# A change to a kernel

A Trainium2 kernel in raw Bass. Each change is traced through the code before it is run; then its result is given, and at the end why.

## The inputs

From the reference program:

~~~python
D_MODEL = 1024
BATCH = 1
SEQ = 128
DEPTH = 2
DEC_BATCH = 1
DEC_SEQ = 512
PAST_LEN = 128
GRID_W = 64
HEAD_DIM = 64
FNET_GROUPS = 8
FNET_GROUP_DIM = 64
FNET_WIDTH = FNET_GROUPS * FNET_GROUP_DIM
CONV_WIDTH = 512
CONV_K = 31
ATTN_HEADS = 8
ATTN_KV_HEADS = 2
ATTN_GROUP = ATTN_HEADS // ATTN_KV_HEADS
ATTN_Q = ATTN_HEADS * HEAD_DIM
ATTN_KV = ATTN_KV_HEADS * HEAD_DIM
WIN_HEADS = 8
WIN_KV_HEADS = 2
WIN_GROUP = WIN_HEADS // WIN_KV_HEADS
WIN_Q = WIN_HEADS * HEAD_DIM
WIN_KV = WIN_KV_HEADS * HEAD_DIM
WINDOW = 128
Q_BLOCK = 128
ROPE_THETA = 10000.0
N_BRANCH = 4
IN_SIZES = (FNET_WIDTH, 2 * CONV_WIDTH, ATTN_Q, ATTN_KV, ATTN_KV, WIN_Q, WIN_KV, WIN_KV, N_BRANCH * D_MODEL)
IN_COLS = sum(IN_SIZES)
N_KEYS = 128
N_EXPERTS = N_KEYS * N_KEYS
PEER_HEADS = 8
PEER_QDIM = 256
PEER_HALF = PEER_QDIM // 2
PEER_TOPK = 16
PEER_CHUNK = 128
EPS = 1e-6
NEG_INF = -1e30
kernel_name = "hybrid_diffusion_prefix_peer_step"
~~~

The reference program's inputs, by name, type and shape:

~~~text
x_prompt: float32 [1, 128, 1024]
x_sample: float32 [1, 512, 1024]
cache_attn_k: float32 [1, 2, 128, 2, 64]
cache_attn_v: float32 [1, 2, 128, 2, 64]
cache_win_k: float32 [1, 2, 128, 2, 64]
cache_win_v: float32 [1, 2, 128, 2, 64]
c: float32 [1, 1024]
c_ctx: float32 [1024]
norm1_g: float32 [2, 1024]
norm2_g: float32 [2, 1024]
w_ada: float32 [2, 1024, 6144]
b_ada: float32 [2, 6144]
w_in: float32 [2, 1024, 7168]
b_gate: float32 [2, 4, 1024]
w_fourier_out: float32 [2, 512, 1024]
conv_dw: float32 [2, 31, 512]
conv_b: float32 [2, 512]
conv_ln_g: float32 [2, 512]
conv_ln_b: float32 [2, 512]
w_conv_out: float32 [2, 512, 1024]
q_norm_g: float32 [2, 64]
k_norm_g: float32 [2, 64]
w_attn_out: float32 [2, 512, 1024]
win_sink: float32 [2, 8]
w_win_out: float32 [2, 512, 1024]
w_out: float32 [2, 1024, 1024]
w_peer_q: float32 [2, 1024, 2048]
peer_subkeys: float32 [2, 2, 128, 128]
peer_u: float32 [2, 16384, 1024]
peer_v: float32 [2, 16384, 1024]
final_norm_g: float32 [1024]
~~~

## The kernel

This version passes the check below. Parts that the changes do not touch are left out, as marked.

~~~python
from contextlib import ExitStack
import numpy as np
import concourse.bass as bass
from concourse import mybir
F32 = mybir.dt.float32
I32 = mybir.dt.int32
U32 = mybir.dt.uint32
ALU = mybir.AluOpType
ACT = mybir.ActivationFunctionType
AX = mybir.AxisListType
P = 128
D = 1024
DEPTH = 2
KD = D // P
TILES = 5
# ... lines 16 to 18 left out
HEADS, KVH, HD = 8, 2, 64
GROUP = HEADS // KVH
# ... lines 21 to 30 left out
SLOTS = PH * TOPK
EPS = 1e-6
# ... lines 33 to 47 stand in the diff
WIDTH = tuple(len(c) * P for c in CHUNKS)
CHUNK = [c for c, tiles in enumerate(CHUNKS) for t in tiles]
PLACE = [tiles.index(t) * P for tiles in CHUNKS for t in tiles]
SPLIT = WIDTH[0]
# ... lines 52 to 79 left out
    homes, before, free, last = [], [], list(range(RING)), {}
# ... lines 81 to 85 left out
        last[s] = n
# ... lines 87 to 91 left out
PP = {}
_o = 0
for _n, _w in (("n1", KD), ("n2", KD), ("bada", 48), ("bg", 32), ("cw", CJ * TAPS), ("cb", CJ), ("lg", CJ), ("lb", CJ)):
    PP[_n] = (_o, _w)
    _o += _w
PPW = _o
class Sig:
    def __init__(self, sem, per, first):
        self.sem, self.per, self.first = sem, per, first
    def at(self, layer, n):
        return layer * self.per + (n + self.first)
# ... lines 103 to 117 left out
def program(nc, ws, cst, tabs, masks, ppd, cvec, rowd, fing, skd, kcd, vcd, tables, xin,
            y_out, nk_out):
    with ExitStack() as ctx:
        def sb(name, shape, dt=F32):
            return ctx.enter_context(nc.sbuf_tensor(name, shape, dt))
        def sig(name, per=1, first=0):
            return Sig(ctx.enter_context(nc.semaphore(name)), per, first)
        x = sb("x", [P, TILES, D])
        H = sb("H", [P, KD * TOK])
        hTc = [H[:, 0:KD * SPLIT].rearrange("p (k n) -> p k n", k=KD), H[:, KD * SPLIT:].rearrange("p (k n) -> p k n", k=KD)]
        A = sb("A", [P, 2560 + 1792 + 6400])
        Fin = A[:, 0:2560].rearrange("p (t n) -> p t n", t=TILES)
        V = A[:, 2560:4352].rearrange("p (b n) -> p b n", b=7)
        TM = A[:, 4352:10752].rearrange("p (t n) -> p t n", t=TILES)
        M = sb("M", [P, TILES * D])
# ... lines 133 to 139 left out
        mTc = [M[:, 0:KD * SPLIT].rearrange("p (k n) -> p k n", k=KD), M[:, KD * SPLIT:].rearrange("p (k n) -> p k n", k=KD)]
        h2 = M[:, :].rearrange("p (t n) -> p t n", t=TILES)
        B = sb("B", [P, 10240 + WS * SLOT_W])
        B1, B2, W = B[:, 0:16 * SPLIT], B[:, 16 * SPLIT:10240], B[:, 10240:]
        BRc = [b.rearrange("p (b j n) -> p b j n", b=4, j=CJ) for b in (B1, B2)]
        YC = B2[:, 3072:3072 + CJ * SPAN].rearrange("p (j n) -> p j n", j=CJ)
        def home(n):
            if n < BLOCKS:
                return W[:, n % WS * SLOT_W:(n % WS + 1) * SLOT_W]
            if n < AT_OP + AGAIN:
                return W[:, n % WS * MG_W:(n % WS + 1) * MG_W]
            return W[:, n % WS * SLOT_W:(n % WS + 1) * SLOT_W] if n % WS < 3 else B2[:, 0:SLOT_W]
        XS = [B[:, 0:1024], B[:, 1024:2048]]
# ... lines 153 to 159 stand in the diff
                W[:, 0:2048], W[:, 2048:4096], W[:, 4096:6144], B2[:, 0:2048], H[:, 2048:4096],
                B2[:, 2048:4096], B2[:, 4096:6144], R[:, 0:2048]]
# ... lines 162 to 171 left out
        QN = [T[:, 0:512], M[:, 4608:5120]]
# ... lines 173 to 178 left out
        acc = A[:, 8192:9216]
# ... lines 180 to 182 left out
        ident, onesD, BC, BSn = [cs[:, i, :] for i in range(4)]
        rope = sb("rope", [P, 2, 4, HD])
        io = sb("io", [P, 2 * TOPK + DEPTH])
        pp = sb("pp", [P, DEPTH, PPW])
        cT = sb("cT", [P, KD, 32])
        row = sb("row", [P, DEPTH, 2 * HD + HEADS])
        nsink = sb("nsink", [P, HEADS])
        skT = sb("skT", [P, 2, P])
        bgh = sb("bgh", [P, DEPTH, 32])
        adaT = sb("adaT", [P, 48, 2])
        aff = sb("aff", [P, 2, 4, KD])
        s1 = sb("s1", [P, 4 * TILES])
        s2 = sb("s2", [P, 2 * PH])
        sm = sb("sm", [P, 8, 2])
# ... lines 197 to 208 stand in the diff
        n_xs = sig("n_xs", 2 * TILES)
        n_tp = sig("n_tp", 2 * TILES)
# ... lines 211 to 214 left out
        qp_ps = sig("qp_ps", N_QP * (TILES - 1))
        qp_ev = sig("qp_ev", N_QP * TILES, 4)
# ... lines 217 to 244 left out
        a_pa = sig("a_pa", UNITS * TILES, 1)
# ... lines 246 to 252 stand in the diff
        mg_g = sig("mg_g", 2 * N_MG)
        mg_sg = sig("mg_sg", 2 * N_MG)
        mg_ev = sig("mg_ev", 2 * N_MG, 2)
        mg_m = sig("mg_m", 2 * KD)
# ... lines 257 to 281 left out
        block = ctx.enter_context(nc.Block())
        @block.sync
        def _(sp):
            for dst, src in ((x[:, :, :], xin.rearrange("(t p) n -> p t n", p=P)),
                             (cs[:, :, :], cst[:, 0:512].rearrange("p (c n) -> p c n", c=4)),
                             (rope[:, :, :, :], cst[:, 512:1024].rearrange("p (c t n) -> p c t n", c=2, t=4)),
                             (io[:, :], cst[:, 1024:1024 + 2 * TOPK + DEPTH]),
                             (pp[:, :, :], ppd.rearrange("p (l n) -> p l n", l=DEPTH)),
# ... lines 290 to 309 stand in the diff
                sp.dma_start(MK, masks[:, :]).then_inc(kv_in.sem, 16)
                sp.dma_start(kTa[:, :, 4 * P:5 * P], kcd[bass.ds(l * 2 * HD, HD), :]
                             .rearrange("p (v n) -> p v n", v=KVH)).then_inc(kv_in.sem, 16)
                sp.dma_start(kTw[:, :, 6 * P:7 * P], kcd[bass.ds(l * 2 * HD + HD, HD), :]
                             .rearrange("p (v n) -> p v n", v=KVH)).then_inc(kv_in.sem, 16)
                sp.dma_start(V[:, 6, :], vcd[bass.ds(l * P, P), :]).then_inc(kv_in.sem, 16)
                sp.wait_ge(kq_ok.sem, kq_ok.at(l, 1))
                for i, src in enumerate((TM[:, 0, 512:640], V[:, 0, 0:128], TM[:, 0, 1152:1280], V[:, 0, 128:256])):
                    sp.dma_start(nk_out[bass.ds((l + i * DEPTH) * P, P), :], src).then_inc(nk_done.sem, 16)
                for n in range(AT_MG, LOADS):
                    load(n)
            sp.wait_ge(layer_done.sem, DEPTH + 1)
            sp.dma_start(R[:, 0:D], fing.partition_broadcast(P)).then_inc(f_g.sem, 16)
            sp.wait_ge(f_y.sem, TILES)
            sp.dma_start(y_out.rearrange("(t p) n -> p t n", p=P), h2).then_inc(out_done.sem, 16)
            sp.wait_ge(out_done.sem, 16)
            sp.wait_ge(nk_done.sem, 64 * DEPTH)
        @block.gpsimd
        def _(pool):
            for l in range(0, DEPTH):
                pool.wait_ge(layer_done.sem, layer_done.at(l, 0))
                pool.memset(convh, 0.0)
                pool.memset(V[:, 5, :], 0.0).then_inc(pads.sem, 1)
# ... lines 333 to 344 left out
                for n in range(TILES * SLOTS):
# ... lines 346 to 354 left out
                    elif s == 5:
                        pool.wait_ge(ei_ok.sem, ei_ok.at(l, PH))
                    elif s == 6:
                        pool.wait_ge(ei_ok.sem, ei_ok.at(l, 2 * PH))
                    elif s == 7:
                        pool.wait_ge(pq_s.sem, pq_s.at(l, 2 * UNITS))
                    elif s >= 12:
# ... lines 362 to 365 left out
                    ).then_inc(got[s].sem, 16)
# ... lines 367 to 373 stand in the diff
                    pe.wait_ge(n_ht.sem, n_ht.at(l, free + 1))
                for k in range(KD):
                    last = pe.transpose(ps[:, bk + k // 4, (k % 4) * P:(k % 4 + 1) * P], xs[:, k * P:(k + 1) * P], ident)
                last.then_inc(n_tp.sem, 1)
            def experts(l, q):
                g = GROUPS[q]
                bk = 4 + (g.tile % 2) * 2
# ... lines 381 to 389 left out
            def mix_gates(l, c, s):
                w, bk, h = home(AT_MG + c * AGAIN + s), s % 2 * 2, hTc[c]
# ... lines 392 to 396 left out
            def mix_branch(l, c, s):
                w, bk, br = home(AT_MG + c * AGAIN + s), s % 2 * 2 + 1, BRc[c]
# ... lines 399 to 401 left out
                last.then_inc(w_used.sem, 1)
            def out_part(l, c, i, part):
                n = AT_OP + c * AGAIN + part
                bk, w, t = i % 2 * 2, home(n), CHUNKS[c][i]
# ... lines 406 to 412 left out
                if t == CHUNKS[c][-1]:
                    last.then_inc(w_used.sem, 1)
                elif part == 3:
                    last.then_inc(op_ps.sem, 1)
            def row_transposes(l, c, i):
                bk, t = i % 2 * 2, CHUNKS[c][i]
# ... lines 419 to 426 left out
            def queries(l, c, hp):
# ... lines 428 to 431 left out
                for k in range(KD):
                    o = k * 256 + hp % 2 * P
                    last = pe.matmul(ps[:, hp % 2, 0:WIDTH[c]], w[:, o:o + P], hTc[c][:, k, :], start=(k == 0), stop=(k == KD - 1))
                last.then_inc(w_used.sem if hp % 2 else pq_ps.sem, 1)
# ... lines 436 to 442 left out
            pe.sem_inc(w_used.sem, WS)
            pe.wait_ge(silu_c.sem, 1)
            pe.wait_ge(c_pad.sem, 1)
            psm = ps[:, :, :].rearrange("p b n -> p (b n)")
# ... lines 447 to 484 stand in the diff
                    pe.wait_ge(cp_ev.sem, cp_ev.at(l, j + 1 - 2))
                    bk = (j % 2) * 4
                    for c in range(2):
                        for bank in range(2):
                            for k in range(KD):
                                last = pe.matmul(ps[:, bk + 2 * c + bank, 0:WIDTH[bank]],
                                                 home(AT_CP + j)[:, k * 256 + c * P:k * 256 + c * P + P], hTc[bank][:, k, :],
                                                 start=(k == 0), stop=(k == KD - 1))
                    last.then_inc(w_used.sem, 1)
                pe.wait_ge(cp_ev.sem, cp_ev.at(l, CJ))
                for q in range(0, N_QP // WS):
                    for s in range(WS):
                        arrived(l, AT_QP + q * WS + s)
                        for t in range(TILES):
                            g = s * TILES + t
                            pe.wait_ge(qp_ev.sem, qp_ev.at(l, q * WS * TILES + g + 1 - 4))
# ... lines 501 to 503 left out
                            last.then_inc(qp_ps.sem if t < TILES - 1 else w_used.sem, 1)
                pe.wait_ge(qp_ev.sem, qp_ev.at(l, N_QP * TILES))
# ... lines 506 to 515 left out
                for j in range(CJ):
# ... lines 517 to 528 left out
                    for bank, lo, hi in ((0, 0, SPLIT), (1, SPLIT, TOK)):
                        pe.matmul(ps[:, bank, 0:hi - lo], BC, G[:, 0, lo:hi], start=True, stop=False)
                        last = pe.matmul(ps[:, bank, 0:hi - lo], BSn, G[:, 1, lo:hi], start=False, stop=True)
# ... lines 532 to 534 left out
                pe.wait_ge(kq_ok.sem, kq_ok.at(l, 1))
                for t in range(TILES):
# ... lines 537 to 558 stand in the diff
                    u0 = n * UNITS
                    pe.wait_ge(qs_ok.sem, qs_ok.at(l, n + 1))
                    pe.wait_ge(a_exp.sem, a_exp.at(l, u0))
                    for u in range(UNITS):
                        last = pe.transpose(ps[0:HD, u // 4, (u % 4) * P:(u % 4 + 1) * P],
                                            QN[u // HEADS][:, (u % HEADS) * HD:(u % HEADS + 1) * HD], ident)
# ... lines 565 to 571 stand in the diff
                        u = ORDER[p]
                        pe.wait_ge(a_exp.sem, a_exp.at(l, u0 + p - 1))
                        q, bk, kv = qT[:, u, :], (p % 2) * 2, (u % HEADS) // GROUP
                        if t is None:
                            keys = kTw[:, kv, 0:P] if windowed(u) else kTa[:, kv, 5 * P:6 * P]
                            last = pe.matmul(ps[:, bk, 0:P], q, keys, start=True, stop=True)
                        elif not windowed(u):
                            for i in range(2):
                                last = pe.matmul(ps[:, bk + i, 0:HALF], q, kTa[:, kv, i * HALF:(i + 1) * HALF],
                                                 start=True, stop=True)
                        else:
                            pe.matmul(ps[:, bk, 0:3 * P], q, kTw[:, kv, bass.ds(t * P, 3 * P)], start=True, stop=False)
                            pe.matmul(ps[:, bk, :].rearrange("p (a c n) -> p a c n", a=2, c=2)[:, :, 0, :], ident,
# ... lines 585 to 587 left out
                    def transposes(p):
# ... lines 589 to 593 left out
                        for i in range(blocks(t, u)):
                            bank, o = (4, i) if i < split else (5, i - split)
                            last = pe.transpose(ps[:, bank, o * P:(o + 1) * P], Pb[p % 2][:, i * P:(i + 1) * P], ident)
                        last.then_inc(a_t.sem, 1)
                    for p in range(UNITS + 1):
                        if p < UNITS:
                            scores(p)
                        if p:
# ... lines 602 to 607 stand in the diff
                for t in range(0, TILES - 1):
                    attention(t + 1, t)
# ... lines 610 to 614 left out
                pe.wait_ge(a_on.sem, a_on.at(l, 4 * TILES))
# ... lines 616 to 621 left out
                pe.wait_ge(mg_m.sem, mg_m.at(l, KD))
# ... lines 623 to 642 left out
                pe.wait_ge(mg_m.sem, mg_m.at(l, 2 * KD))
# ... lines 644 to 664 left out
        def _(act):
# ... lines 666 to 675 left out
            def sigmoid(l, c, s):
# ... lines 677 to 679 left out
                act.activation(SG[s % 2][:, 0:w], ps[:, s % 2 * 2, 0:w], ACT.Tanh, bias=bgh[:, l, b * KD + j:b * KD + j + 1],
                               scale=0.5).then_inc(mg_sg.sem, 1)
            def row_copy(l, c, i):
                t = CHUNKS[c][i]
                act.wait_ge(h2_ps.sem, h2_ps.at(l, t + 1))
                act.copy(h2[:, t, :].rearrange("p (b n) -> p b n", b=2), ps[:, i % 2 * 2:i % 2 * 2 + 2, :]).then_inc(h2_ev.sem, 1)
            def score_copy(l, c, hp):
# ... lines 687 to 689 left out
                last = act.copy(both[:, :, o:o + P], ps[:, 2 + hp % 2, 0:2 * P].rearrange("p (t n) -> p t n", n=P))
                if c:
                    last = act.copy(KS[4][:, o:o + P], ps[:, 2 + hp % 2, 2 * P:3 * P])
# ... lines 693 to 699 stand in the diff
                    act.wait_ge(pq_sp.sem, pq_sp.at(l, c * UNITS + hp - 1))
                act.copy(QS[hp % 2][:, 0:WIDTH[c]], ps[:, hp % 2, 0:WIDTH[c]]).then_inc(pq_q.sem, 1)
            def experts(l, q):
# ... lines 703 to 712 left out
                for n in g.pe:
                    p, o = PE_AT[n], n % (2 * SLOTS)
                    act.wait_ge(pe_used.sem, pe_used.at(l, p + 1 - DIAGS))
                    act.activation(diag[p % DIAGS], ident, ACT.Copy, scale=wgt[:, o:o + 1]).then_inc(diag_ok.sem, 1)
            act.sem_inc(qp_ev.sem, 4)
            act.sem_inc(fo_g.sem, 1)
# ... lines 719 to 725 stand in the diff
            act.activation(cT[:, :, 0:2], cT[:, :, 0:2], ACT.Silu).then_inc(silu_c.sem, 1)
            for l in range(0, DEPTH):
                ppl = pp[:, :, :].rearrange("p l n -> p (l n)")
                def par(name, i):
                    return ppl[:, bass.ds(l * PPW + (PP[name][0] + i), 1)]
                roots(l, 0)
                act.wait_ge(aff_ok.sem, aff_ok.at(l, 1))
# ... lines 733 to 739 stand in the diff
                    act.activation(G[:, j % 2, SPLIT:TOK], ps[:, bk + 1, 0:TOK - SPLIT], ACT.Sigmoid).then_inc(cp_sg.sem, 1)
                act.wait_ge(pads.sem, pads.at(l, 1))
                for c in range(N_QP):
                    for t in range(TILES):
                        g = c * TILES + t
# ... lines 745 to 751 stand in the diff
                            last = act.copy(TM[:, t, o:o + 256], src)
                        elif c == 4:
                            act.copy(TM[:, t, 512:640], src[:, 0:P])
                            last = act.copy(TM[:, t, 1152:1280], src[:, P:2 * P])
                        elif c == 5:
                            last = act.copy(V[:, t, :], src)
                        else:
                            last = act.copy(Fin[:, t, (c - 6) * 256:(c - 5) * 256], src)
# ... lines 760 to 764 left out
                for j in range(CJ):
# ... lines 766 to 780 left out
                    act.copy(BRc[1][:, 0, j, :], ps[:, 1, 0:TOK - SPLIT]).then_inc(fo_o.sem, 1)
                act.wait_ge(ln_n.sem, ln_n.at(l, 1))
                for j in range(CJ):
                    gap = 2 * PAD
                    act.activation(BRc[0][:, 1, j, 0:P], YC[:, j, 0:P], ACT.Silu, bias=par("lb", j), scale=par("lg", j))
                    act.activation(BRc[0][:, 1, j, P:SPLIT], YC[:, j, P + gap:SPLIT + gap], ACT.Silu,
                                   bias=par("lb", j), scale=par("lg", j))
                    last = act.activation(BRc[1][:, 1, j, :], YC[:, j, SPLIT + gap:SPAN], ACT.Silu,
                                          bias=par("lb", j), scale=par("lg", j))
                last.then_inc(ln_o.sem, 1)
                act.wait_ge(kt_ps.sem, kt_ps.at(l, 1))
                for t in range(TILES):
                    blk = 5 if t == 0 else t - 1
                    act.copy(kTa[:, :, blk * P:(blk + 1) * P], ps[0:HD, t, 0:256].rearrange("p (v n) -> p v n", v=2))
                    last = act.copy(kTw[:, :, t * P:(t + 1) * P], ps[0:HD, t, 256:512].rearrange("p (v n) -> p v n", v=2))
                last.then_inc(kt_ev.sem, 1)
                def outputs(n, g):
                    u, o = ORDER[4 * g], PLACE[n]
# ... lines 799 to 805 stand in the diff
                    act.copy(qT[:, 0:8, :], ps[0:HD, 0:2, :].rearrange("p b (u n) -> p (b u) n", n=P)).then_inc(qt_a.sem, 1)
                    if n:
                        outputs(n - 1, 3)
                    def exps(p):
# ... lines 810 to 813 left out
                        bk, e = (p % 2) * 2, p % 2
                        nb = blocks(t, u)
                        if nb == 5:
                            src = ps[:, bk:bk + 2, 0:HALF]
# ... lines 818 to 824 left out
                    def pt_copy(p):
                        u = ORDER[p]
                        nb, split = blocks(t, u), dve_blocks(t, u)
                        if nb == split:
                            act.sem_inc(a_pa.sem, 1)
# ... lines 830 to 833 left out
                        act.copy(PT[windowed(u)][:, split:nb, SIDE[p], :],
                                 ps[:, 5, 0:(nb - split) * P].rearrange("p (i n) -> p i n", n=P)).then_inc(a_pa.sem, 1)
                    for p in range(UNITS + 1):
                        if p < UNITS:
                            exps(p)
                        if p:
# ... lines 840 to 845 stand in the diff
                outputs(TILES - 1, 3)
# ... lines 847 to 889 left out
        def _(v):
            def square_sum(t, to):
                return v.scalar_tensor_tensor(out=to, in0=x[:, t, :], scalar=1.0, in1=x[:, t, :], op0=ALU.mult, op1=ALU.mult,
                                              accum_out=s1[:, 2 * TILES + t:2 * TILES + t + 1])
            def means(ssq):
                v.drain()
                v.tensor_scalar(out=s1[:, 0:TILES], in0=s1[:, 2 * TILES:3 * TILES], scalar1=1.0 / D, scalar2=EPS,
                                op0=ALU.mult, op1=ALU.add).then_inc(ssq.sem, 1)
# ... lines 898 to 907 left out
            v.memset(cT[:, :, 2:32], 0.0).then_inc(c_pad.sem, 1)
            v.sem_inc(cp_ev.sem, 2)
            v.sem_inc(a_pd.sem, 1)
            v.sem_inc(mg_ev.sem, 2)
            pass
            v.sem_inc(pe_used.sem, DIAGS)
            v.wait_ge(cst_in.sem, 7 * 16)
            v.tensor_scalar(out=bgh[:, :, :], in0=pp[:, :, PP["bg"][0]:PP["bg"][0] + PP["bg"][1]], scalar1=0.5, scalar2=None,
                            op0=ALU.mult)
            v.drain().then_inc(layer_done.sem, 1)
            for l in range(0, DEPTH):
                ppl = pp[:, :, :].rearrange("p l n -> p (l n)")
                rowl = row[:, :, :].rearrange("p l n -> p (l n)")
                def par(name, i=0, n=1):
# ... lines 922 to 942 stand in the diff
                        v.tensor_copy(aff[:, s, 2 * part + 1, :], adaT[:, 3 * part * KD:(3 * part + 1) * KD, s])
                    v.drain().then_inc(aff_ok.sem, 1)
# ... lines 945 to 962 stand in the diff
                    bk = (j % 2) * 4
                    gap = 3 * PAD
                    v.tensor_tensor(out=convh[:, j, PAD:PAD + P], in0=ps[:, bk, 0:P], in1=G[:, j % 2, 0:P], op=ALU.mult)
                    v.tensor_tensor(out=convh[:, j, gap + P:gap + SPLIT], in0=ps[:, bk, P:SPLIT], in1=G[:, j % 2, P:SPLIT],
                                    op=ALU.mult)
                    v.tensor_tensor(out=convh[:, j, gap + SPLIT:gap + TOK], in0=ps[:, bk + 1, 0:TOK - SPLIT],
                                    in1=G[:, j % 2, SPLIT:TOK], op=ALU.mult).then_inc(cp_ev.sem, 1)
                v.drain()
                for j in range(CJ):
                    v.tensor_scalar(out=YC[:, j, :], in0=convh[:, j, 0:SPAN], scalar1=par("cw", j * TAPS),
                                    scalar2=par("cb", j), op0=ALU.mult, op1=ALU.add)
                chf = M[:, 0:CJ * CPAD]
# ... lines 975 to 1029 left out
                v.tensor_scalar(out=RSTD.rearrange("p (b n) -> p b n", b=2), in0=ps[:, 2:4, 0:h], scalar1=EPS, scalar2=None,
                                op0=ALU.add).then_inc(ln_v.sem, 1)
# ... lines 1032 to 1037 left out
                def attention(n, t):
                    u0 = n * UNITS
                    v.wait_ge(qt_ps.sem, qt_ps.at(l, n + 1))
                    v.tensor_copy(qT[:, 8:16, :], ps[0:HD, 2:4, :].rearrange("p b (u n) -> p (b u) n", n=P)).then_inc(qt_d.sem, 1)
                    def maxima(p):
                        u, bk, e = ORDER[p], (p % 2) * 2, p % 2
# ... lines 1044 to 1078 left out
                    for p in range(UNITS + 1):
                        if p:
                            inverse(p - 1)
                        if p < UNITS:
# ... lines 1083 to 1088 stand in the diff
                def gate_diagonals(i):
                    if i:
                        v.wait_ge(rw_ps.sem, rw_ps.at(l, i))
                    j0 = (2 + 3 * (i // 4)) * KD + (i % 2) * 4
                    v.tensor_tensor(out=T[:, 0:512].rearrange("p (j n) -> p j n", j=4),
                                    in0=ident.unsqueeze(1).broadcast_to([P, 4, P]),
                                    in1=adaT[:, j0:j0 + 4, (i // 2) % 2].unsqueeze(2).broadcast_to([P, 4, P]),
                                    op=ALU.mult).then_inc(rw_dg.sem, 1)
                def mix(c, s):
                    n, w, bk = c * N_MG + s, WIDTH[c], s % 2 * 2 + 1
# ... lines 1099 to 1105 stand in the diff
                    if s % 4:
                        v.tensor_tensor(out=dst, in0=dst, in1=to, op=ALU.add)
                        last = v.drain()
                    if s % 4 == 3:
                        last.then_inc(mg_m.sem, 1)
# ... lines 1111 to 1117 stand in the diff
                                    in1=grow[:, 0, min(t, 1), :].rearrange("p (b n) -> p b n", b=2), op=ALU.mult).then_inc(op_x.sem, 1)
                    v.drain()
                    v.tensor_tensor(out=x[:, t, :], in0=x[:, t, :], in1=to, op=ALU.add)
                    v.drain()
                    square_sum(t, to)
# ... lines 1123 to 1206 left out
                def sums(q):
                    g = GROUPS[q]
                    for n in g.dve:
                        v_row, o = ring[HOME[n]][:, D:ROW], n % (2 * SLOTS)
                        if g.place == 0:
                            last = v.tensor_scalar(out=acc, in0=v_row, scalar1=wgt[:, o:o + 1], scalar2=None, op0=ALU.mult)
                        else:
                            v.wait_ge(dve_used.sem, dve_used.at(l, DVE_AT[n]))
                            last = v.scalar_tensor_tensor(out=acc, in0=v_row, scalar=wgt[:, o:o + 1], in1=acc, op0=ALU.mult,
                                                          op1=ALU.add)
                        last.then_inc(dve_used.sem, 1)
                def residual(t):
                    v.drain()
                    v.wait_ge(pe_used.sem, pe_used.at(l, PE_BY[t]))
                    a2 = acc.rearrange("p (b n) -> p b n", b=2)
                    v.tensor_tensor(out=a2, in0=a2, in1=ps[:, 4 + (t % 2) * 2:6 + (t % 2) * 2, :], op=ALU.add)
                    v.drain()
                    v.tensor_tensor(out=acc, in0=acc, in1=grow[:, 1, min(t, 1), :], op=ALU.mult)
# ... lines 1225 to 1230 stand in the diff
                    products(q)
# ... lines 1232 to 1293 left out
                for q in range(AT_END, N_GROUPS):
# ... lines 1295 to 1298 left out
                    elif g.tile in (2, 3):
                        select(g.tile + 1, g.place // 4)
                sums(N_GROUPS - 1)
# ... lines 1302 to 1310 stand in the diff
                v.scalar_tensor_tensor(out=h2[:, t, :], in0=x[:, t, :], scalar=s1[:, 3 * TILES + t:3 * TILES + t + 1],
# ... lines 1312 to 1314 left out
ORDER = [0, 1, 2, 3, 8, 9, 10, 11, 4, 5, 6, 7, 12, 13, 14, 15]
# ... lines 1316 to 1320 left out
def shape_constants():
# ... lines 1322 to 1344 left out
    lo, up, no = np.where(k >= q, 0, NEG), np.where(k <= q, 0, NEG), np.full((P, P), NEG)
    mask = np.concatenate([m for t in range(4) for m in (no if t == 0 else lo, no if t == 3 else up)], 1).astype(np.float32)
    return cst, tab, mask
def kernel(**inp):
# ... lines 1349 to 1351 left out
    def cols(w, width=256):
        d, k, n = w.shape
        return w.reshape(d, k // P, P, n // width, width).transpose(0, 3, 2, 1, 4).reshape(d, n // width, P, -1)
    w_in = g["w_in"]
    f, c_a, c_g, aq, ak, av, wq, wk, wv, gl = np.split(
        w_in, np.cumsum([512, 512, 512, 512, 128, 128, 512, 128, 128]), axis=2)
# ... lines 1358 to 1364 left out
    ws = np.concatenate([cols(g["w_ada"]), cols(conv), cols(aq), cols(wq), cols(np.concatenate([ak, wk, av, wv], 2)), cols(f),
# ... lines 1366 to 1390 left out
~~~

## The check

Each version is built for the chip and then run in the instruction-level simulator with its race detector on. The run must end, and the outputs must be finite and agree with the reference within bounds. A version can fail by a data race, a semaphore race, a deadlock, NaN or inf, wrong values, a read of memory that it has not written, or a refusal by the build. The simulator fills memory that was never written with NaN and refuses most reads of bytes that still belong to an earlier tile.

## Change 1, to the kernel above

~~~diff
--- before.py
+++ after.py
@@ -33,15 +33,33 @@
 SCALE = HD ** -0.5
 NEG = -1e30 / SCALE
 N_MOD, N_CP, N_QP, N_MG, N_OP, N_PQ = 24, 4, 8, 32, 4, 8
-AT_CP = N_MOD
+AHEAD = 8
+AT_CP = 0
 AT_QP = AT_CP + N_CP
-AT_MG = AT_QP + N_QP
+AT_MD = AT_QP + N_QP
+AT_MG = AT_MD + N_MOD
 AT_OP = AT_MG + N_MG
 AT_PQ = AT_OP + N_OP
 BLOCKS = AT_PQ + N_PQ
 AGAIN = BLOCKS - AT_MG
 LOADS = BLOCKS + AGAIN
 WS = 4
+def nth(l, n):
+    return AHEAD + l * LOADS + n - (AHEAD if l == DEPTH - 1 and n >= AT_MG else 0)
+def used(l, n):
+    return WS + nth(l, n)
+def ws_block(l, n):
+    if n < AT_MD:
+        return l * BLOCKS + N_MOD + n
+    if n < AT_MG:
+        m = n - AT_MD
+        return l * BLOCKS + AHEAD + m if m < N_MOD - AHEAD else (l + 1) * BLOCKS + m - (N_MOD - AHEAD)
+    return l * BLOCKS + n - (AGAIN if n >= BLOCKS else 0)
+MODS = [[(l, q) for q in range(2, 6)] + [(l + 1, q) for q in range(2) if l + 1 < DEPTH] for l in range(DEPTH)]
+MOD_AT = [{(None, -1): 0, (1, -1): 1, (2, -1): 2, (2, 8): 3, (3, -1): 4, (4, -1): 5}, {(None, -1): 0, (1, -1): 1, (2, -1): 2, (3, -1): 3}]
+MOD_OUT = [{(n or 0, p + i): j for (n, p), j in at.items()} for at in MOD_AT for i in (2,)]
+MOD_TP = [{(n or 0, p + i): j for (n, p), j in at.items()} for at in MOD_AT for i in (4,)]
+MOD_ADD = [{(n or 0, p + i): j for (n, p), j in at.items()} for at in MOD_AT for i in (6,)]
 SLOT_W = 2048
 MG_W = 12 * P
 CHUNKS = ((0, 1), (2, 3, 4))
@@ -153,7 +171,8 @@
         JX = B[:, 3584:4608]
         XSc = [[A[:, 4096:5120], A[:, 5120:6144]], [B2[:, 2048:3072], B2[:, 3072:4096]]]
         JXc = [A[:, 8192:9216], B2[:, 4096:5120]]
-        AR = B[:, 2048:2048 + 6 * 256]
+        AR = B[:, 2048:2048 + 2 * 256]
+        AM = M[:, 3328:3584]
         R = sb("R", [P, 5376])
         ring = [B1[:, 0:ROW], B1[:, ROW:2 * ROW], A[:, 4096:6144], H[:, 0:ROW], W[:, 6144:8192], A[:, 0:2048],
                 A[:, 2048:4096],
@@ -197,12 +216,15 @@
         ps = ctx.enter_context(nc.psum_tensor("ps", [P, 8, 512], F32))
         cst_in = sig("cst_in")
         layer_done = sig("layer_done", 1, 1)
-        w_in = [sig(f"w_in{s}", 16 * LOADS // WS) for s in range(WS)]
-        w_used = sig("w_used", LOADS, WS)
+        w_in = [sig(f"w_in{s}") for s in range(WS)]
+        w_used = sig("w_used")
         c_pad = sig("c_pad")
         silu_c = sig("silu_c")
-        mod_ev = sig("mod_ev", 2)
-        mod_t = sig("mod_t", 2)
+        mod_ev = sig("mod_ev")
+        mod_t = sig("mod_t")
+        md_ar = sig("md_ar", 6)
+        md_tp = sig("md_tp", 6)
+        md_ok = sig("md_ok", 6)
         aff_ok = sig("aff_ok", 2)
         n_ssq = sig("n_ssq", 3)
         n_sq = sig("n_sq", 3)
@@ -246,7 +268,7 @@
         a_pd = sig("a_pd", UNITS * TILES, 1)
         a_p = sig("a_p", UNITS * TILES)
         a_o = sig("a_o", 4 * TILES)
-        a_on = sig("a_on", 4 * TILES, 2)
+        a_on = sig("a_on", 4 * TILES)
         rw_dg = sig("rw_dg", 8)
         rw_ps = sig("rw_ps", 8)
         rw_ev = sig("rw_ev", 8, 2)
@@ -290,20 +312,24 @@
                              (cT[:, :, 0:2], cvec.rearrange("p (k s) -> p k s", k=KD)),
                              (row[:, :, :], rowd.partition_broadcast(P))):
                 sp.dma_start(dst, src).then_inc(cst_in.sem, 16)
+            for n in range(AHEAD):
+                if n >= WS:
+                    sp.wait_ge(w_used.sem, n + 1)
+                sp.dma_start(home(n), ws[n * P:(n + 1) * P, :]).then_inc(w_in[n % WS].sem, 16)
             for l in range(0, DEPTH):
                 sp.wait_ge(layer_done.sem, layer_done.at(l, 0))
                 def load(n):
-                    sp.wait_ge(w_used.sem, w_used.at(l, n if n in range(BLOCKS, BLOCKS + WS) else
-                                                     AT_OP + AGAIN if n in range(AT_OP + AGAIN, AT_OP + AGAIN + WS) else n + 1 - WS))
-                    block = l * BLOCKS + (n if n < BLOCKS else n - AGAIN)
-                    width = MG_W if AT_MG <= block - l * BLOCKS < AT_OP else SLOT_W
+                    sp.wait_ge(w_used.sem, used(l, n) if n in range(BLOCKS, BLOCKS + WS) else
+                               used(l, AT_OP + AGAIN) if n in range(AT_OP + AGAIN, AT_OP + AGAIN + WS) else nth(l, n) + 1)
+                    block = ws_block(l, n)
+                    width = MG_W if AT_MG <= n < AT_OP or BLOCKS <= n < AT_OP + AGAIN else SLOT_W
                     sp.dma_start(home(n)[:, 0:width], ws[block * P:(block + 1) * P, 0:width]).then_inc(w_in[n % WS].sem, 16)
-                for n in range(AT_CP):
+                for n in range(AT_CP, AT_QP):
                     load(n)
                 sp.dma_start(R[:, 0:4352], tabs[:, :]).then_inc(tab_in.sem, 16)
                 sp.dma_start(skT[:, :, :], skd[bass.ds(l * P, P), :].rearrange("p (c n) -> p c n", c=2))\
                     .then_inc(sk_in.sem, 16)
-                for n in range(AT_CP, AT_MG):
+                for n in range(AT_QP, AT_MD + 4 * len(MODS[l])):
                     load(n)
                 sp.wait_ge(fo_ops.sem, fo_ops.at(l, CJ))
                 sp.wait_ge(ln_o.sem, ln_o.at(l, 1))
@@ -367,7 +393,7 @@
         @block.tensor
         def _(pe):
             def arrived(l, n):
-                pe.wait_ge(w_in[n % WS].sem, w_in[n % WS].at(l, (n // WS + 1) * 16))
+                pe.wait_ge(w_in[n % WS].sem, (nth(l, n) // WS + 1) * 16)
             def norm_transposes(l, t, at, xs, bk, free):
                 pe.wait_ge(n_xs.sem, n_xs.at(l, at + 1))
                 if free is not None:
@@ -447,38 +473,48 @@
             for l in range(0, DEPTH):
                 pe.wait_ge(layer_done.sem, layer_done.at(l, 0))
                 def modulation(q):
-                    o = q * 256 if q < 2 else 512 + q * 256
                     for s0 in (0, 2):
                         for s in (s0, s0 + 1):
-                            arrived(l, q * WS + s)
+                            pe.wait_ge(w_in[s].sem, (q + 1) * 16)
                         for k in range(KD):
                             for s in (s0, s0 + 1):
-                                last = pe.matmul(psm[32 * s:32 * s + 32, o:o + 256], cT[:, k, :],
+                                last = pe.matmul(psm[32 * s:32 * s + 32, q * 256:q * 256 + 256], cT[:, k, :],
                                                  home(q * WS + s)[:, k * 256:(k + 1) * 256], start=(k == 0), stop=(k == KD - 1))
                                 if k == KD - 1:
                                     last.then_inc(w_used.sem, 1)
-                def modulation_columns(part):
-                    pe.wait_ge(mod_ev.sem, mod_ev.at(l, part + 1))
-                    for m in (range(4), range(4, 12))[part]:
-                        o = 512 + m * P if part == 0 else (m - 4) * P
-                        last = pe.transpose(psm[:, o:o + P], AR[:, m * P:(m + 1) * P], ident)
+                def modulation_columns():
+                    pe.wait_ge(mod_ev.sem, 1)
+                    for m in range(4):
+                        last = pe.transpose(psm[:, 512 + m * P:512 + (m + 1) * P], AR[:, m * P:(m + 1) * P], ident)
                     last.then_inc(mod_t.sem, 1)
+                def vector_products(j):
+                    for s in range(WS):
+                        arrived(l, AT_MD + j * WS + s)
+                    pe.wait_ge(md_ok.sem, md_ok.at(l, j))
+                    for k in range(KD):
+                        for s in range(WS):
+                            last = pe.matmul(ps[32 * s:32 * s + 32, 7, 0:256], cT[:, k, :],
+                                             home(AT_MD + j * WS + s)[:, k * 256:(k + 1) * 256], start=(k == 0), stop=(k == KD - 1))
+                            if k == KD - 1:
+                                last.then_inc(w_used.sem, 1)
+                def vector_transposes(j):
+                    pe.wait_ge(md_ar.sem, md_ar.at(l, j + 1))
+                    for m in range(2):
+                        last = pe.transpose(ps[:, 7, 256 + m * P:256 + (m + 1) * P], AM[:, m * P:(m + 1) * P], ident)
+                    last.then_inc(md_tp.sem, 1)
                 def first_norm(t):
                     norm_transposes(l, t, t, XS[t % 2], 4 + t % 2 * 2, t - 2 if t >= 2 else None)
-                modulation(0)
+                if l == 0:
+                    modulation(0)
                 first_norm(0)
                 first_norm(1)
-                modulation(1)
-                modulation_columns(0)
-                modulation(2)
+                if l == 0:
+                    modulation(1)
+                    modulation_columns()
                 first_norm(2)
-                modulation(3)
                 first_norm(3)
-                modulation(4)
-                modulation(5)
                 first_norm(4)
-                modulation_columns(1)
-                pe.wait_ge(aff_ok.sem, aff_ok.at(l, 2))
+                pe.wait_ge(aff_ok.sem, aff_ok.at(l, 1))
                 pe.wait_ge(n_ht.sem, n_ht.at(l, TILES))
                 for j in range(CJ):
                     arrived(l, AT_CP + j)
@@ -537,22 +573,23 @@
                     for i, c in enumerate((512, 576, 1152, 1216)):
                         last = pe.transpose(ps[0:HD, t, i * P:(i + 1) * P], TM[:, t, c:c + HD], ident)
                 last.then_inc(kt_ps.sem, 1)
-                def keep_running(n, times):
-                    pe.wait_ge(a_on.sem, a_on.at(l, 4 * n - 1))
+                def keep_running(bk, times):
+                    if bk == 7:
+                        pe.wait_ge(md_ok.sem, md_ok.at(l, len(MODS[l])))
                     for i in range(times):
-                        pe.matmul(ps[:, 6, 0:384], ident, hTc[1][:, i % KD, :], start=True, stop=True)
-                keep_running(0, 10)
+                        pe.matmul(ps[:, bk, 0:384], ident, hTc[1][:, i % KD, :], start=True, stop=True)
+                vector_products(MOD_AT[l][(None, -1)])
                 pe.wait_ge(kt_ev.sem, kt_ev.at(l, 1))
                 def values(n, t, g):
                     u, at = ORDER[4 * g], 4 * n + g
                     pt, nb, c = PT[windowed(u)], blocks(t, u), (u % HEADS) // GROUP * HD + windowed(u) * P
                     pe.wait_ge(a_pa.sem, a_pa.at(l, n * UNITS + 4 * g + 4))
                     pe.wait_ge(a_pd.sem, a_pd.at(l, n * UNITS + 4 * g + 4))
-                    pe.wait_ge(a_on.sem, a_on.at(l, at - 1))
+                    pe.wait_ge(a_on.sem, a_on.at(l, at))
                     for i in range(nb):
                         block = 0 if t is None else (1, 2, 3, 4, 6)[i] if not windowed(u) else t + i if i < 3 else 6
                         for odd in range(2):
-                            last = pe.matmul(ps[odd * HD:odd * HD + HD, 6 + g % 2, 0:2 * P], V[:, block, c:c + HD],
+                            last = pe.matmul(ps[odd * HD:odd * HD + HD, 6, 0:2 * P], V[:, block, c:c + HD],
                                              pt[:, i, 2 * odd:2 * odd + 2, :], start=(i == 0), stop=(i == nb - 1))
                     last.then_inc(a_o.sem, 1)
                 def attention(n, t):
@@ -565,7 +602,12 @@
                     last.then_inc(qt_ps.sem, 1)
                     if n:
                         values(n - 1, t - 1 if t else None, 3)
-                    keep_running(n, 6 if n < 2 else 2)
+                    if n == 0:
+                        keep_running(6, 6)
+                    elif (n, -1) in MOD_AT[l]:
+                        vector_products(MOD_AT[l][(n, -1)])
+                    else:
+                        keep_running(7, 2)
                     pe.wait_ge(qt_a.sem, qt_a.at(l, n + 1))
                     pe.wait_ge(qt_d.sem, qt_d.at(l, n + 1))
                     def scores(p):
@@ -602,6 +644,10 @@
                             transposes(p - 1)
                         if p in (5, 9, 13):
                             values(n, t, p // 4 - 1)
+                        if p >= 0 and (n, p) in MOD_AT[l]:
+                            vector_products(MOD_AT[l][(n, p)])
+                        if (n, p) in MOD_TP[l]:
+                            vector_transposes(MOD_TP[l][(n, p)])
                 attention(0, None)
                 pe.wait_ge(kv_in.sem, kv_in.at(l, 64))
                 pe.wait_ge(pads.sem, pads.at(l, 2))
@@ -693,7 +739,7 @@
                 last.then_inc(pq_s.sem, 1)
             def query_copy(l, c, hp):
                 if hp % 2:
-                    act.wait_ge(w_used.sem, w_used.at(l, AT_PQ + c * AGAIN + hp // 2 + 1))
+                    act.wait_ge(w_used.sem, used(l, AT_PQ + c * AGAIN + hp // 2 + 1))
                 else:
                     act.wait_ge(pq_ps.sem, pq_ps.at(l, c * UNITS // 2 + hp // 2 + 1))
                 if hp >= 2:
@@ -719,7 +765,6 @@
             act.sem_inc(fo_o.sem, 1)
             act.sem_inc(a_exp.sem, 2)
             act.sem_inc(a_pa.sem, 1)
-            act.sem_inc(a_on.sem, 2)
             act.sem_inc(rw_ev.sem, 2)
             act.sem_inc(pq_s.sem, 2)
             act.wait_ge(cst_in.sem, 7 * 16)
@@ -733,7 +778,7 @@
                 for t in range(TILES):
                     modulate(l, t, t, 0, 4 + t % 2 * 2)
                 for j in range(CJ):
-                    act.wait_ge(w_used.sem, w_used.at(l, AT_CP + j + 1))
+                    act.wait_ge(w_used.sem, used(l, AT_CP + j + 1))
                     act.wait_ge(cp_ev.sem, cp_ev.at(l, j - 1))
                     bk = (j % 2) * 4 + 2
                     act.activation(G[:, j % 2, 0:SPLIT], ps[:, bk, 0:SPLIT], ACT.Sigmoid)
@@ -745,7 +790,7 @@
                         if t < TILES - 1:
                             act.wait_ge(qp_ps.sem, qp_ps.at(l, c * (TILES - 1) + t + 1))
                         else:
-                            act.wait_ge(w_used.sem, w_used.at(l, AT_QP + c + 1))
+                            act.wait_ge(w_used.sem, used(l, AT_QP + c + 1))
                         src = ps[:, g % 4, 0:256]
                         if c < 4:
                             o = (0, 256, 640, 896)[c]
@@ -799,7 +844,7 @@
                     j = (u % HEADS) // 2
                     act.wait_ge(a_o.sem, a_o.at(l, 4 * n + g + 1))
                     act.copy(BRc[CHUNK[n]][:, 3 if windowed(u) else 2, j:j + 2, o:o + P],
-                             ps[:, 6 + g % 2, 0:2 * P].rearrange("p (j n) -> p j n", n=P)).then_inc(a_on.sem, 1)
+                             ps[:, 6, 0:2 * P].rearrange("p (j n) -> p j n", n=P)).then_inc(a_on.sem, 1)
                 def attention(n, t):
                     u0 = n * UNITS
                     act.wait_ge(qt_ps.sem, qt_ps.at(l, n + 1))
@@ -840,6 +885,10 @@
                             pt_copy(p - 1)
                         if p in (6, 10, 14):
                             outputs(n, p // 4 - 1)
+                        if (n, p) in MOD_OUT[l]:
+                            j = MOD_OUT[l][(n, p)]
+                            act.wait_ge(w_used.sem, used(l, AT_MD + (j + 1) * WS))
+                            act.copy(AM, ps[:, 7, 0:256]).then_inc(md_ar.sem, 1)
                 attention(0, None)
                 for t in range(0, TILES - 1):
                     attention(t + 1, t)
@@ -922,21 +971,35 @@
                     return ppl[:, bass.ds(l * PPW + (PP[name][0] + i), n)]
                 def rowp(o, n):
                     return rowl[:, bass.ds(l * (2 * HD + HEADS) + o, n)]
-                bada = par("bada", 0, 48).rearrange("p (q s h) -> p q h s", q=6, s=WS)
                 ad5 = adaT[:, :, :].rearrange("p (q s h) c -> p q h s c", q=6, s=WS)
                 psv = ps[:, :, :].rearrange("p b n -> p (b n)")
-                def modulation(part):
-                    v.wait_ge(w_used.sem, w_used.at(l, (8, N_MOD)[part]))
-                    lo, hi = ((0, 512), (512, 1536))[part]
-                    v.tensor_copy(AR[:, lo:hi], psv[:, part * 1024:part * 1024 + hi - lo]).then_inc(mod_ev.sem, 1)
-                    v.wait_ge(mod_t.sem, mod_t.at(l, part + 1))
-                    for m in (range(4), range(4, 12))[part]:
-                        o = 512 + m * P if part == 0 else (m - 4) * P
-                        v.tensor_tensor(out=ad5[:, m // 2, m % 2],
-                                        in0=psv[:, o:o + P].rearrange("p (s c) -> p s c", s=WS)[:, :, 0:2],
-                                        in1=bada[:, m // 2, m % 2].unsqueeze(2).broadcast_to([P, WS, 2]), op=ALU.add)
-                    v.drain()
-                    gain = par(("n1", "n2")[part], 0, KD)
+                def bias_of(lm, q, h):
+                    o = lm * PPW + PP["bada"][0] + q * KD
+                    return ppl[:, o:o + KD].rearrange("p (s h) -> p h s", s=WS)[:, h].unsqueeze(2).broadcast_to([P, WS, 2])
+                def add_bias(lm, q, at):
+                    for h in range(2):
+                        v.tensor_tensor(out=ad5[:, q, h], in0=psv[:, at + h * P:at + (h + 1) * P]
+                                        .rearrange("p (s c) -> p s c", s=WS)[:, :, 0:2], in1=bias_of(lm, q, h), op=ALU.add)
+                def modulation():
+                    v.wait_ge(w_used.sem, WS + AHEAD)
+                    v.tensor_copy(AR, psv[:, 0:512]).then_inc(mod_ev.sem, 1)
+                    v.wait_ge(mod_t.sem, 1)
+                    for q in range(2):
+                        add_bias(0, q, 512 + q * 256)
+                    affine(0, 0)
+                def vector(j):
+                    lm, q = MODS[l][j]
+                    v.wait_ge(md_tp.sem, md_tp.at(l, j + 1))
+                    add_bias(lm, q, 7 * 512 + 256)
+                    v.drain().then_inc(md_ok.sem, 1)
+                    if q == 1:
+                        affine(lm, 0)
+                    if q == 4:
+                        affine(lm, 1)
+                def affine(lm, part):
+                    v.drain()
+                    o = lm * PPW + PP[("n1", "n2")[part]][0]
+                    gain = ppl[:, o:o + KD]
                     for s in range(2):
                         v.scalar_tensor_tensor(out=aff[:, s, 2 * part, :], in0=adaT[:, (1 + 3 * part) * KD:(2 + 3 * part) * KD, s],
                                                scalar=1.0, in1=gain, op0=ALU.add, op1=ALU.mult)
@@ -945,18 +1008,19 @@
                 def first_norm(t):
                     normed(l, t, XS[t % 2], t - 2 if t >= 2 else None)
                 v.tensor_scalar(out=nsink[:, :], in0=rowp(2 * HD, HEADS), scalar1=-1.0, scalar2=None, op0=ALU.mult)
-                for t in range(TILES):
-                    square_sum(t, JX)
-                    v.drain()
+                if l == 0:
+                    for t in range(TILES):
+                        square_sum(t, JX)
+                        v.drain()
                 means(n_ssq)
                 inverse_roots(n_sq, n_sq.at(l, 1))
                 first_norm(0)
                 first_norm(1)
-                modulation(0)
+                if l == 0:
+                    modulation()
                 first_norm(2)
                 first_norm(3)
                 first_norm(4)
-                modulation(1)
                 v.wait_ge(pads.sem, pads.at(l, 1))
                 for j in range(CJ):
                     v.wait_ge(cp_sg.sem, cp_sg.at(l, j + 1))
@@ -1083,6 +1147,8 @@
                             maxima(p)
                         if p:
                             pt_copy(p - 1)
+                        if (n, p) in MOD_ADD[l]:
+                            vector(MOD_ADD[l][(n, p)])
                 attention(0, None)
                 for t in range(0, TILES - 1):
                     attention(t + 1, t)
@@ -1099,7 +1165,7 @@
                     dst = mTc[c][:, s // 4, :]
                     to = dst if s % 4 == 0 else PR[:, 0:w]
                     v.wait_ge(mg_sg.sem, mg_sg.at(l, n + 1))
-                    v.wait_ge(w_used.sem, w_used.at(l, AT_MG + c * AGAIN + s + 1))
+                    v.wait_ge(w_used.sem, used(l, AT_MG + c * AGAIN + s + 1))
                     v.scalar_tensor_tensor(out=to, in0=SG[s % 2][:, 0:w], scalar=1.0, in1=ps[:, bk, 0:w], op0=ALU.add, op1=ALU.mult)\
                         .then_inc(mg_ev.sem, 1)
                     last = v.drain()
@@ -1111,7 +1177,7 @@
                 def mixed(c, i):
                     bk, t, to = i % 2 * 2, CHUNKS[c][i], JXc[c]
                     if t == CHUNKS[c][-1]:
-                        v.wait_ge(w_used.sem, w_used.at(l, AT_PQ + c * AGAIN))
+                        v.wait_ge(w_used.sem, used(l, AT_PQ + c * AGAIN))
                     else:
                         v.wait_ge(op_ps.sem, op_ps.at(l, t + 1 - c))
                     v.tensor_tensor(out=to.rearrange("p (b n) -> p b n", b=2), in0=ps[:, bk:bk + 2, :],
@@ -1225,6 +1291,8 @@
                     v.drain()
                     xt = x[:, t, :]
                     v.tensor_tensor(out=xt, in0=xt, in1=acc, op=ALU.add)
+                    v.drain()
+                    square_sum(t, acc)
                     v.drain().then_inc(tile_done.sem, 1)
                 def experts(q):
                     g = GROUPS[q]
@@ -1302,9 +1370,6 @@
                 residual(TILES - 1)
                 v.drain().then_inc(layer_done.sem, 1)
             v.wait_ge(f_g.sem, 16)
-            for t in range(TILES):
-                square_sum(t, JX)
-                v.drain()
             means(f_ss)
             inverse_roots(f_sq, 1)
             for t in range(TILES):
~~~

### Trace

1. The diff in order.
   - Constants: `AT_CP=0`, `AT_QP=4`, `AT_MD=12`, `AT_MG=36`, `AT_OP=68`, `AT_PQ=72`, `BLOCKS=80`, `AGAIN=44`, `LOADS=124`. New helpers are `nth`, `used` and `ws_block`, with tables `MODS`, `MOD_AT`, `MOD_OUT`, `MOD_TP` and `MOD_ADD`.
   - Buffers: `AR` shrinks to 512 columns and `AM` appears in `M[:, 3328:3584]`.
   - Semaphores: `w_in`, `w_used`, `mod_ev` and `mod_t` lose their period. `md_ar`, `md_tp` and `md_ok` are new, and `a_on` loses its offset of 2.
   - Sync queue: eight blocks are preloaded, the wait counts change, and the second load loop now runs to `AT_MD + 4 * len(MODS[l])`.
   - TensorE: `modulation` runs in layer 0 only. `vector_products` and `vector_transposes` use bank 7, `values` uses bank 6 only, and `keep_running` takes a bank.
   - ScalarE: waits move to `used`, `outputs` reads bank 6, and `AM` is filled from bank 7.
   - VectorE: `modulation`, `vector`, `affine` and `add_bias` are new or rewritten. `square_sum` moves into `residual`, and the final square sums go.

2. Does the load numbering still match the slots? `nth(0,n)=8+n`. `nth(1,n)=132+n` below 36 and `124+n` from 36 on. Layer 1 loads n=0..27 (nth 132..159) and then n=36 (nth 160), so there is no gap. Each offset is a multiple of 4, so `n % WS` and `nth % WS` agree and `(nth//WS+1)*16` counts the arrivals on each slot. Numbering closes.

3. Does each load fetch the right weights? The host puts 24 modulation blocks first. n=0..11 gives block `l*80+24+n`. n=12..27 gives `l*80+8..23`, which is q=2..5. n=28..35 gives `(l+1)*80+0..7`, the next layer's q=0,1. From 36 on the block is n, less 44 for the second pass. `MODS[0]` has 6 entries and loads 24 blocks; `MODS[1]` has 4 and loads 16. Contents agree.

4. Is `w_used` right for slot reuse? It starts at 4 through `pe.sem_inc(w_used.sem, WS)`. For n below 80, a load with ordinal r replaces ordinal r-4, so it needs 4+(r-4)+1 = r+1, which is `nth(l, n) + 1`. The preload waits n+1 for n=4..7, which matches. The readers' `used(l, AT_CP+j+1)` is 4+8+j+1 in layer 0, exactly past block j. The arithmetic is sound, so what remains is when the consumers of n=12..35 run.

5. The sync engine's program in layer 0, run by hand. It loads 0..3, then the tables, then `for n in range(AT_QP, AT_MD + 4 * len(MODS[l]))`, which is n=4..35. Only after that loop come `sp.wait_ge(fo_ops.sem, ...)`, `sp.wait_ge(ln_o.sem, ...)` and the four DMAs that increment `kv_in`: `MK`, `kTa`, `kTw` and `V[:, 6, :]`, 16 each, 64 in all.
   - n=12 waits 21, meaning 17 ordinals used (0..16). Those are the eight preloads, the four conv blocks (ordinals 8..11) and five projection blocks. Reached.
   - n=15 waits 24 and is reached during the projections.
   - n=16 waits 25: ordinals 0..20 used. Ordinal 20 is n=12, the first block of j=0.
   - n=19 waits 28: ordinals 0..23 used, the end of j=0.
   - n=20 waits 29: ordinal 24, which is n=16, the first block of j=1, must be used.

6. When does TensorE use j=0 and j=1? `vector_products(MOD_AT[l][(None, -1)])` is j=0, before `kt_ev`. Its arrivals n=12..15 are issued, and `md_ok.at(0,0)=0` passes. It adds 4, so `w_used` = 4+8+4+8+4 = 28. Loads 16..19 can then be issued, and the sync engine stops at n=20, needing 29.

7. Can j=1 run before `kv_in`? `MOD_AT[0]` gives `(1, -1): 1`. In attention(0), `n == 0` takes `keep_running(6, 6)`, and no key `(0, p)` exists in `MOD_AT[0]`, so the inner loop issues no products either. j=1 sits inside attention(1,0). The printed TensorE code reads `attention(0, None)` and then `pe.wait_ge(kv_in.sem, kv_in.at(l, 64))`, and only later `for t in range(0, TILES - 1): attention(t + 1, t)`. TensorE needs 64 on `kv_in` before it reaches j=1.

8. The cycle. TensorE waits for `kv_in` 64. Its only printed producers are the sync DMAs behind the load loop. The sync engine waits at load(20) for `w_used` 29. The 29th increment belongs to j=1 on TensorE, behind the `kv_in` wait. Could another engine raise `w_used` or load the cache? The ScalarE and VectorE uses of `w_used` are waits, and gpsimd's printed prelude writes only pads. The mask and cache loads are issued by `sp` alone. The old loop ended at `AT_MG`, after the projection blocks, all consumed before attention, so the `kv_in` DMAs were reachable. Nothing in the new code moves them ahead of the loop. The cycle stands, whatever the timing.

9. Remaining places, briefly. Bank 7: the products' four groups lie in four quadrants, and the Trainium skill's PSUM page puts the `first_mm` clear per bank and quadrant, so the interleave over s is safe. The product columns 0:256 are copied by ScalarE before `md_ar` releases the transposes into 256:512, and `md_ok` releases the next product. Middle trip: j=2 adds at (2,5) on VectorE before j=3 at (2,8) on TensorE. Last: j=5 is at (4,-1), after j=4's add at (3,5). In layer 1, `keep_running(7, 2)` at n=4 waits for `md_ok` 10, given by j=3 at (3,5).

10. `a_on`: `values` waits `at` completed outputs with one bank. For n=0, g=1 at TensorE p=9 needs `outputs(0,0)`, issued at ScalarE p=6. This closes, and the 20 increments match `at(l, 4*TILES)`.

11. `aff_ok`: 1 from `modulation`, 2 from (0,q=4), 3 from (1,q=1), equal to `at(1,1)`, and 4 from (1,q=4). Counts close. `AM` inside `M` and earlier users of bank 7 depend partly on left-out lines; nothing printed shows a conflict.

12. Weighing. Numbering, contents, bank 7 and `a_on` hold. The load loop ahead of the cache DMAs forms a closed wait between the sync engine and TensorE in layer 0, on every schedule and before any output is stored. The forecast is a hang, with `w_used` at 28 against 29 and `kv_in` at 0 against 64.

Verdict before the run: it deadlocks (chance of passing: 4 in 100).

### Result

The version deadlocked.

~~~text
DeadlockException: Deadlock detected!
simulate(): machine quiescent with 21 timeline(s) still parked — deadlock:
  core 0 I-115: parked on SemWait { wait: SyncWait { sync_type: semaphore, id: 106, ant_name: Some("w_used"), wait_mode: sem_ge_imm, wait_value: Some(29), wait_reg: None }, receive_overhead_ns: 0 }
  core 0 I-16078: parked on SemWait { wait: SyncWait { sync_type: semaphore, id: 146, ant_name: Some("qt_ps"), wait_mode: sem_ge_imm, wait_value: Some(2), wait_reg: None }, receive_overhead_ns: 8 }
  core 0 I-21742: parked on SemWait { wait: SyncWait { sync_type: semaphore, id: 146, ant_name: Some("qt_ps"), wait_mode: sem_ge_imm, wait_value: Some(2), wait_reg: None }, receive_overhead_ns: 7 }
  core 0 I-600: parked on SemWait { wait: SyncWait { sync_type: semaphore, id: 146, ant_name: Some("qt_ps"), wait_mode: sem_ge_imm, wait_value: Some(2), wait_reg: None }, receive_overhead_ns: 35 }
[cut]
~~~

## Trying a fix

Steps 5 to 8 found it. I-115's `w_used` wait for 29 is load(20); the three `qt_ps` waits for 2 await attention(1, 0); the other timelines are cut. The repair must issue the `kv_in` DMAs before any load that needs a product block behind them.

~~~diff
--- before.py
+++ after.py
@@ -330,5 +330,5 @@
                 sp.dma_start(skT[:, :, :], skd[bass.ds(l * P, P), :].rearrange("p (c n) -> p c n", c=2))\
                     .then_inc(sk_in.sem, 16)
-                for n in range(AT_QP, AT_MD + 4 * len(MODS[l])):
+                for n in range(AT_QP, AT_MD + WS):
                     load(n)
                 sp.wait_ge(fo_ops.sem, fo_ops.at(l, CJ))
@@ -343,5 +343,5 @@
                 for i, src in enumerate((TM[:, 0, 512:640], V[:, 0, 0:128], TM[:, 0, 1152:1280], V[:, 0, 128:256])):
                     sp.dma_start(nk_out[bass.ds((l + i * DEPTH) * P, P), :], src).then_inc(nk_done.sem, 16)
-                for n in range(AT_MG, LOADS):
+                for n in (*range(AT_MD + WS, AT_MD + 4 * len(MODS[l])), *range(AT_MG, LOADS)):
                     load(n)
             sp.wait_ge(layer_done.sem, DEPTH + 1)
~~~

Loads 12 to 15 wait only for projection blocks, so `sp` reaches the cache and `nk_out` DMAs without a product. Loads 16 to 35 then follow j=0 to j=4 as each frees its slots, and load order and counts stay. `kq_ok` precedes j=0 on TensorE, so that wait closes. The remaining risk is a hidden conflict of `AM` or bank 7 with left-out lines; it weighs less than the closed order. Chance of passing: 80 in 100.

The patched version passed the check.

The pass confirms the cycle and the new order; the patched version was not run on a chip. The patch cures the fault and keeps every product. It puts loads 16 to 19 behind the cache DMAs and `nk_out` stores, though they need j=0, which already stands behind `kq_ok`. By the order of the printed code, ending the early loop at `AT_MD + 2 * WS`, with the late loop starting there, would close as well; that form was not run. The forecast's "Loads 16 to 35" fits layer 0; layer 1 ends at 27.

## Why change 1 failed

The deciding rule comes from the code: each queue issues in order, and the two waits enclose each other. Before the change, each load ahead of the cache DMAs waited only for blocks that TensorE used before attention. A chip would hang as well. The Trainium skill's page on debugging hangs names an unsatisfiable set of semaphore waits as a cause, and no timing frees this one.

The trace in hindsight. The forecast was right, and steps 5 to 8 decided it. The stuck counts of `w_used` and `kv_in` are derived from the code; the message prints only the values waited for, and TensorE's wait for `kv_in` is not among its printed lines.

Step 11 left the earlier users of `AM` and bank 7 open on left-out lines. The patched version keeps both unchanged, so its pass settles that doubt for the check. The same holds for the ordinals and block contents of steps 2 to 4 and the `a_on` and `aff_ok` counts of steps 10 and 11. No second fault showed.

To carry over. When weight loads with slot-reuse waits are added to a queue that also issues other DMAs, find for each load the consumer that its wait needs, and check that this consumer does not wait, directly or through another engine, for a DMA queued behind that load. The first load that needs a product block is not enough: load(16) needs j=0 and closes, while load(20) needs j=1 and does not.
